# A change to a kernel

A Trainium2 kernel in raw Bass. Each change is traced through the code before it is run; then its result is given, and at the end why.

## The inputs

From the reference program:

~~~python
D_MODEL = 1024
BATCH = 1
SEQ = 512
DEPTH = 1
CHUNK = 64
D_MIX = D_MODEL
RET_WIDTH = D_MIX // 2
RET_HEADS = 4
RET_HEAD_DIM = RET_WIDTH // RET_HEADS
POOL_WIDTH = D_MIX - RET_WIDTH
POOL_WINDOWS = (2, 4, 8, 16)
POOL_GROUPS = len(POOL_WINDOWS)
POOL_GROUP_WIDTH = POOL_WIDTH // POOL_GROUPS
D_IN = 4 * RET_WIDTH + POOL_WIDTH
ROPE_BASE = 10000.0
N_EXPERTS = 32
TOP_K = 4
D_FF_EXPERT = D_MODEL
SWIGLU_LIMIT = 7.0
SWIGLU_ALPHA = 1.702
MOE_BLOCK = 128
EPS = 1e-6
kernel_name = "hybrid_retention_pool_moe_block"
_drawn_inputs = setup_inputs
def setup_inputs(seed: int = 0) -> dict:
    key = jax.random.key(seed)
    ks = jax.random.split(key, 16)
    f32 = jnp.float32
    L, E, D, F = DEPTH, N_EXPERTS, D_MODEL, D_FF_EXPERT
    return {
        "x": jax.random.normal(ks[0], (BATCH, SEQ, D), f32),
        "norm_mix_w": 1.0 + 0.02 * jax.random.normal(ks[1], (L, D), f32),
        "w_in": jax.random.normal(ks[2], (L, D, D_IN), f32) * D ** -0.5,
        "ret_norm_w": 1.0 + 0.02 * jax.random.normal(ks[3], (L, RET_WIDTH), f32),
        "w_pool": jax.random.normal(ks[4], (L, POOL_GROUPS, POOL_GROUP_WIDTH, POOL_GROUP_WIDTH), f32) * POOL_GROUP_WIDTH ** -0.5,
        "pool_scale": 1.0 + 0.02 * jax.random.normal(ks[5], (L, POOL_WIDTH), f32),
        "w_out": jax.random.normal(ks[6], (L, D_MIX, D), f32) * D_MIX ** -0.5,
        "norm_ffn_w": 1.0 + 0.02 * jax.random.normal(ks[7], (L, D), f32),
        "w_router": jax.random.normal(ks[8], (L, D, E), f32) * D ** -0.5,
        "b_router": 0.01 * jax.random.normal(ks[9], (L, E), f32),
        "w_gu": jax.random.normal(ks[10], (L, E, D, 2 * F), f32) * D ** -0.5,
        "b_gu": 0.02 * jax.random.normal(ks[11], (L, E, 2 * F), f32),
        "w_down": jax.random.normal(ks[12], (L, E, F, D), f32) * F ** -0.5,
        "b_down": 0.02 * jax.random.normal(ks[13], (L, E, D), f32),
        "norm_final_w": 1.0 + 0.02 * jax.random.normal(ks[14], (D,), f32),
    }
def setup_inputs(seed=0):
    import zlib
    import numpy as np
    out = dict(_drawn_inputs(seed))
    spreads = {}
    factors = {'ret_norm_w': 3.325, 'b_gu': 6.197, 'b_down': 7.044, 'norm_final_w': 2.87}
    for name, (base, spread) in spreads.items():
        noise = np.random.default_rng([zlib.crc32(name.encode()), seed]).standard_normal(out[name].shape)
        drawn = base * np.exp(spread * noise) if base else spread * noise
        out[name] = __import__('jax').numpy.asarray(drawn.astype(out[name].dtype))
    for name, factor in factors.items():
        out[name] = (out[name] * factor).astype(out[name].dtype)
    return out
~~~

## The kernel

This version passes the check below. Parts that the changes do not touch are left out, as marked.

~~~python
# ... lines 1 to 3 stand in the diff
ALU = mybir.AluOpType
ACT = mybir.ActivationFunctionType
AX_X = mybir.AxisListType.X
F32 = mybir.dt.float32
BF16 = mybir.dt.bfloat16
F16 = mybir.dt.float16
I32 = mybir.dt.int32
U32 = mybir.dt.uint32
P = 128
CAP = 88
# ... lines 14 to 16 left out
LIMIT = 7.0
ALPHA = 1.702
CHUNK = 64
SCALE_X = 16.0
SCALE_W = 32.0
# ... lines 22 to 27 stand in the diff
    E = w_router.shape[2]
    F = w_down.shape[2]
    NT = S // P
    KD = D // P
    W = w_in.shape[2] // 5
    H = W // P
    NF = 2 * F // P
# ... lines 35 to 38 left out
    GU_CH = KD
    DN_CH = F // P // 2
    CH = GU_CH + DN_CH
    RAW = CH // 2
    SLOTS = RAW + 2
    SLOT = 2 * F
    GB = 4
    PER = NF // GB
    assert D == F and W == 512 and H == 4 and NT == 4 and GU_CH == 8 and S == 512 and PER * CAP <= 512 and CAP <= P - E
    x_kept = nc.dram_tensor("x_kept", [S, D], F32, kind="Internal").ap()
    planes = nc.dram_tensor("planes", [ROWS_K, D], F32, kind="Internal").ap()
    nothing = nc.dram_tensor("nothing", [1, P], F32, kind="Internal").ap()
    with ExitStack() as ctx:
        def sb(name, shape, dt=F32):
            return ctx.enter_context(nc.sbuf_tensor(name, shape, dt))
        def sem(name):
            return ctx.enter_context(nc.semaphore(name))
        ring = sb("ring", [P, CH, SLOT])
# ... lines 57 to 62 left out
        reg_h = region(KD * S)
        reg_vg = region(2048 + 2048 + 2560)
        reg_d = region(2048)
        reg_r = region(2048)
        reg_p = region(2112 + 1056 + 2048)
        hT = reg_h.bitcast(F16).rearrange("p (i k s) -> p i k s", i=2, k=KD)
        mixT = reg_h.bitcast(F16).rearrange("p (i k s) -> p i k s", i=2, k=KD)
# ... lines 70 to 74 left out
        dec = reg_d.rearrange("p (h c) -> p h c", h=H)
# ... lines 76 to 85 left out
        bgu_raw = reg_p[0:64, 3168:5216]
        parts = reg_vg[:, 0:4096].bitcast(F16).rearrange("p (i t d) -> p i t d", i=2, t=NT)
        nf_row = reg_vg[:, 4096:5120]
        h2T = reg_d.rearrange("p (b k c) -> p b k c", b=2, k=KD)
# ... lines 90 to 97 stand in the diff
        of_kth = reg_p[:, 2816:3328].rearrange("p (t k e) -> p t k e", t=NT, k=TOP_K)
        BD = P - E
# ... lines 100 to 102 left out
        wgT = reg_d[:, 512:512 + S]
# ... lines 104 to 120 left out
        wr_sb = sb("wr_sb", [P, KD, E])
# ... lines 122 to 141 left out
        meta = sb("meta", [P, E, NT, 3], F16)
# ... lines 143 to 150 left out
        ps = ctx.enter_context(nc.psum_tensor("ps", [P, 8, 512], F32))
# ... lines 152 to 163 left out
        for first, order in ((0, wide), (4, turned)):
            for n, key in enumerate(order):
                bank_of[key], turn_of[key] = first + n % 4, n // 4
# ... lines 167 to 191 left out
        wpool_loaded = sem("wpool_loaded")
        router_loaded = sem("router_loaded")
# ... lines 194 to 199 stand in the diff
        std_ready = sem("std_ready")
        xn_ready = sem("xn_ready")
# ... lines 202 to 245 left out
        nf_loaded = sem("nf_loaded")
        counts_ready = sem("counts_ready")
# ... lines 248 to 254 stand in the diff
        gathered = sem("gathered")
        xT_ready = sem("xT_ready")
# ... lines 257 to 263 stand in the diff
        meta_done = sem("meta_done")
        meta_ready = sem("meta_ready")
        spare_placed = sem("spare_placed")
        kept_stored = [sem(f"kept_stored{i}") for i in range(2)]
        zeroed = sem("zeroed")
        kept_loaded = [sem(f"kept_loaded{t}") for t in range(NT)]
# ... lines 270 to 276 stand in the diff
        tail_loaded = sem("tail_loaded")
        wg_turned = sem("wg_turned")
# ... lines 279 to 293 left out
        def win_half(a, half):
            return a[..., half * KD * W // 2:(half + 1) * KD * W // 2]
# ... lines 296 to 310 left out
        def raw_slot(h, q, c):
            if isinstance(h, int) and nth(2 * h + q, c) < CH:
                return phase(c)
            return (CH * q + c + 6) % SLOTS
        def loaded(h, q, c):
            if isinstance(h, int) and nth(2 * h + q, c) < CH:
                return 16 * (nth(2 * h + q, c) // RAW + 1)
            if raw_slot(h, q, c) < RAW:
                return 48 * h + 16 * ((CH * q + c - DN_CH - CH - 2) // SLOTS + 3)
            return 48 * h + 16 * ((CH * q + c - DN_CH - CH) // SLOTS + 1)
# ... lines 321 to 324 left out
        def nth(s, c):
            return CH * s + c - DN_CH
# ... lines 327 to 334 left out
        def act_high(act, slot, r):
            return act.activation(split_of(slot)[:, 0, :], raw(r), ACT.Copy, scale=SCALE_W)
        def dve_low(dve, slot, r):
            return dve.scalar_tensor_tensor(split_of(slot)[:, 1, :], raw(r), SCALE_W,
                                            split_of(slot)[:, 0, :], ALU.mult, ALU.subtract)
        MISC = ps[:, 6:8, :]
        GU = ps[:, 0:4, 0:PER * CAP]
        YT = ps[:, 4:6, 0:4 * CAP]
        ROWS = ps[0:CAP, 4:6, :]
        def pe_gather(pe, i):
            for d in range(KD):
                o = (MISC if i == 0 else YT)[:, d // 4, (d % 4) * CAP:(d % 4 + 1) * CAP]
                for t in range(NT):
                    mm = pe.matmul(o, parts[:, i, t, d * P:(d + 1) * P], onehot[:, t, :],
# ... lines 349 to 355 left out
        def pe_meta(pe, e):
            for t in range(NT):
                mm = pe.matmul(MISC[0:CAP, 1, 4 * CAP:4 * CAP + 3], onehot[:, t, :],
                               meta[:, bass.ds(e, 1), t, :].rearrange("p a c -> p (a c)"),
                               start=(t == 0), stop=(t == NT - 1), skip_group_check=True)
            return mm
# ... lines 362 to 368 stand in the diff
                    pe.matmul(GU[:, b, j * CAP:(j + 1) * CAP], bgu_parts[:, gu_cols(b, j)],
                              own[:, bass.ds(e, 1)].to_broadcast([P, CAP]), start=(j == 0), stop=False,
                              skip_group_check=True)
        def pe_gu(pe, slot, q, k, b):
            for j in range(PER):
                mm = product(pe, GU[:, b, j * CAP:(j + 1) * CAP], split_of(slot), gu_cols(b, j), xT[:, q], k,
                             False, k == KD - 1)
            return mm
        def pe_down(pe, slot, f):
            w = split_of(slot)
            for half in range(2):
                col = (f % 2) * D + half * 512
                for n, (i, j) in enumerate(((0, 0), (0, 1), (1, 0))):
                    mm = pe.matmul(ROWS[:, half, :], actT[:, j, f, :], w[:, i, col:col + 512], start=f == 0 and n == 0,
                                   stop=f == KD - 1 and n == 2, skip_group_check=True)
            return mm
        def dve_onehot(dve, e, first_rank):
            return dve.tensor_tensor(
                onehot, ranks[:, bass.ds(first_rank, CAP)].unsqueeze(1).to_broadcast([P, NT, CAP]),
                rank1[:, bass.ds(e, 1), :].rearrange("p a t -> p (a t)").unsqueeze(2).to_broadcast([P, NT, CAP]),
                ALU.is_equal)
        def act_xT(act, q, i):
            src = (MISC if i == 0 else YT)[:, :, 0:4 * CAP]
            return act.activation(xT[:, q, i].rearrange("p (a k) c -> p a (k c)", a=2), src, ACT.Copy)
        def act_slots(act, e, b, rows):
            act.activation(slot_meta[0:CAP, bass.ds(e, 1), 0:2].rearrange("p a c -> p (a c)"),
                           MISC[0:CAP, 1, 4 * CAP:4 * CAP + 2], ACT.Copy,
                           scale=1.0 / (SCALE_A * SCALE_W * SCALE_G), accum_out=slot_gate[0:CAP, bass.ds(e, 1)])
            return act.activation(rows, MISC[0:CAP, 1, 4 * CAP + 2:4 * CAP + 3], ACT.Identity,
                                  bias=no_row[0:CAP, :])
        def pool_scatter(pool, rows):
            return pool.indirect_dma_start(out=planes,
# ... lines 401 to 422 stand in the diff
            eng.wait_ge(counts_ready, 1)
# ... lines 424 to 445 left out
        def _(sp):
            def load_x(t):
                sp.dma_start(x_sb[:, t, :], xt_d[:, t, :]).then_inc(x_loaded[t], 16)
            def load_win0(half):
                src = w_in[0, half * D // 2:(half + 1) * D // 2, 0:W].rearrange("(k p) c -> p k c", p=P)
                dst = win_half(win(0), half).rearrange("p (k c) -> p k c", k=KD // 2)
# ... lines 452 to 458 left out
            for c in range(1, 5):
# ... lines 460 to 465 left out
                sp.dma_start(win(c).rearrange("p (k c) -> p k c", k=KD), src).then_inc(win_loaded[c], 16)
                if c == 1:
                    sp.dma_start(reg_r[:, 0:1024], rope).then_inc(rope_loaded, 16)
                    sp.dma_start(reg_d, decay).then_inc(dec_loaded, 16)
# ... lines 470 to 473 left out
            def early(n):
                if n < GU_CH:
                    load_gu(sp, n, 0, n % RAW).then_inc(slot_loaded[n % RAW], 16)
                else:
                    load_gu(sp, n - GU_CH, 1, n % RAW).then_inc(slot_loaded[n % RAW], 16)
            def chunk(h, q, c):
                s = 2 * h + q
                slot = raw_slot(h, q, c)
                if isinstance(h, int) and nth(s, c) < CH + 2:
                    i = nth(s, c) - CH
                    sp.wait_ge(kept_stored[i], 32)
                    sp.wait_ge(xn2_ready, 2 * i + 2)
                else:
                    sp.wait_ge(low_ready, nth(s, c) - SLOTS + 1)
                ins = load_gu(sp, c, s, slot) if c < GU_CH else load_dn(sp, c - GU_CH, s - 1, slot)
# ... lines 489 to 506 left out
            for i in range(2):
                sp.dma_start(bgu_raw[32 * i:32 * i + E, :], b_gu[0]).then_inc(bgu_loaded, 16)
# ... lines 509 to 525 left out
            for c in range(DN_CH + 2, CH):
                chunk(0, 1, c)
            with sp.Fori(1, E // 2) as h:
                for q in range(2):
                    for c in range(CH):
                        chunk(h, q, c)
            for j in range(DN_CH):
                slot = raw_slot(E // 2, 0, j)
                sp.wait_ge(low_ready, nth(E, j) - SLOTS + 1)
                load_dn(sp, j, E - 1, slot).then_inc(slot_loaded[slot], 16)
            most = most_slots(sp)
            def last_split():
                sp.wait_ge(low_ready, CH * E)
            def one(e, b, n):
                for c in range(CH):
                    if c >= RAW:
                        sp.wait_ge(more["low"], CH * (n - 1) + c - RAW + 1)
                    ins = load_gu(sp, c, e, c % RAW) if c < GU_CH else load_dn(sp, c - GU_CH, e, c % RAW)
# ... lines 544 to 548 left out
            def rest():
# ... lines 550 to 553 left out
                for i in range(2 * NT):
                    t, k = i // 2, 2 * (i % 2)
                    sp.wait_ge(low_ready, nth(E, DN_CH + i) - SLOTS + 1)
# ... lines 557 to 564 left out
        def _(pool):
# ... lines 566 to 568 left out
            pool.tensor_tensor(win_half(win_split(1)[:, 1], 1), win_half(win(1), 1), win_half(win_split(1)[:, 0], 1),
                               ALU.subtract).then_inc(win_pool_low, 1)
            pool.wait_ge(rw_loaded, 16)
            for t in range(NT):
                pool.wait_ge(silu_ready, t + 1)
                pool.tensor_tensor(gate_sb[:, t, :], gate_sb[:, t, :], rw_sb, ALU.mult).then_inc(gate_ready, 1)
            step = 0
            pool.wait_ge(pad_ready, 1)
            for n, g in enumerate(reversed(range(H))):
# ... lines 578 to 582 left out
                while w < WINDOWS[g]:
                    dst = psum_a if src is not psum_a else psum_b
                    pool.tensor_tensor(dst[:, w:PADS + S], src[:, w:PADS + S], src[:, 0:PADS + S - w], ALU.add)\
# ... lines 586 to 591 left out
                pool.tensor_tensor(src[:, PADS:2 * PADS], src[:, PADS:2 * PADS], corr[:, g, :], ALU.mult)\
                    .then_inc(window_ready, 1)
            pool.wait_ge(small_loaded, 16)
            pool.wait_ge(window_ready, H)
# ... lines 596 to 601 stand in the diff
                    pool.wait_ge(scattered, 16 * e)
                pool.wait_ge(row_ready, 2 * e + 2)
# ... lines 604 to 609 left out
            def one(e, b, n):
                pool.wait_ge(more["meta"], n)
                pool.tensor_tensor(pool_pad[0:64, :], no_row[0:64, :], no_row[0:64, :], ALU.add)                    .then_inc(more["pad"], 1)
# ... lines 613 to 625 left out
        def _(act):
# ... lines 627 to 634 left out
            def root(width, n):
# ... lines 636 to 638 left out
                act.activation(std[:, r, 0:width], ss[:, r, 0:width], ACT.Sqrt, bias=eps_t[:, :], scale=1.0 / n)\
# ... lines 640 to 646 left out
            def turned_h(t):
                act.wait_ge(x_turned, t + 1)
                for i in range(2):
                    act.activation(hT[:, 0, 4 * i:4 * i + 4, t * P:(t + 1) * P],
                                   bank(("x", t, i)).rearrange("p (k c) -> p k c", k=4), ACT.Copy, scale=SCALE_X)\
                        .then_inc(h_high, 1)
            def high_win(c):
# ... lines 654 to 659 left out
                for half in (0, 1):
                    if c == 1 and half == 1:
                        act.activation(win_half(win(c), half), win_half(win(c), half), ACT.Copy, scale=SCALE_W)\
                            .then_inc(win_scaled, 1)
                        act.wait_ge(win_scaled, 1)
                        act.activation(win_half(win_split(c)[:, 0], half), win_half(win(c), half), ACT.Copy)\
                            .then_inc(win_high, 1)
                        continue
                    act.activation(win_half(win_split(c)[:, 0], half), win_half(win(c), half), ACT.Copy,
                                   scale=SCALE_W).then_inc(win_high, 1)
            def high_win0(half):
                act.wait_ge(win_loaded[0] if half else win0_loaded, 16)
                act.activation(win_half(win_split(0)[:, 0], half), win_half(win(0), half), ACT.Copy,
                               scale=SCALE_W).then_inc(win_high, 1)
# ... lines 674 to 684 left out
            def qk(n):
                act.wait_ge(qk_turned, n + 1)
                act.activation(qk_tile(0, n), bank(("qk", n)).rearrange("p (h c) -> p h c", h=H), ACT.Copy, scale=SCALE_X)\
                    .then_inc(qk_high, 1)
            def gate_sig(t):
                act.wait_ge(z_done, 8 + t + 1)
                act.activation(gate_sb[:, t, :], bank(("z", 8 + t)), ACT.Sigmoid, scale=UNSCALE).then_inc(sig_gate, 1)
# ... lines 692 to 703 left out
            def high_wout(half, piece):
# ... lines 705 to 709 left out
                act.activation(wout_piece(wout_split(half)[:, 0], piece), wout_piece(wout(half), piece), ACT.Copy,
                               scale=SCALE_W).then_inc(wout_high, 1)
            high_win(4)
            for t, (half, piece) in enumerate(((1, 0), (1, 1), (0, 0), (0, 1))):
                high_wout(half, piece)
                act.wait_ge(z_done, 12 + t + 1)
                ins = act.activation(v_sb[:, t, :], bank(("z", 12 + t)), ACT.Copy, scale=UNSCALE)
                free(ins, ("z", 12 + t))
            for h in range(H):
# ... lines 719 to 728 left out
                ins = act.activation(pT[:, H - 1 - h, PADS:PADS + S], bank(("z", 16 + h)), ACT.Copy, scale=UNSCALE)
                free(ins, ("z", 16 + h))
            for h in range(H):
                act.wait_ge(mix_turned, h + 1)
                act.wait_ge(z_done, 20)
                act.activation(mixT[:, 0, h, :], bank(("mix", h)), ACT.Copy, scale=SCALE_X).then_inc(mix_high, 1)
            act.wait_ge(scale_made, 1)
            for n, g in enumerate(reversed(range(H))):
                act.wait_ge(pool_done, n + 1)
                act.activation(mixT[:, 0, H + g, :], bank(("pool", n)), ACT.Copy, scale=ps_w[:, g:g + 1])\
# ... lines 739 to 747 left out
            def high_part(t):
                act.wait_ge(xn2_ready, t + 1)
                act.activation(parts[:, 0, t, :], xn2[:, t % 2], ACT.Copy, scale=SCALE_X).then_inc(hi_ready, 1)
            def turned_h2(t):
# ... lines 752 to 754 left out
                for i in range(2):
                    ins = act.activation(h2T[:, t % 2, 4 * i:4 * i + 4, :].rearrange("p k c -> p (k c)"),
                                         bank(("h2", t, i)), ACT.Copy)
                    free(ins, ("h2", t, i))
            def high(h, q, c):
                r = raw_slot(h, q, c)
                act.wait_ge(slot_loaded[r], loaded(h, q, c))
                act.wait_ge(chunk_used, nth(2 * h + q, c) - RAW + 1)
# ... lines 763 to 769 left out
            for t in range(NT):
                norm2(t)
                high_part(t)
                if t == 0:
                    first_high(3)
# ... lines 775 to 780 stand in the diff
            for t in range(NT):
                act.wait_ge(top_ready, t + 1)
# ... lines 783 to 798 left out
            def finish_rows(e, done, first=False):
                act.wait_ge(chunk_used, done)
                act.wait_ge(meta_ready, e + 1)
                if first:
                    act.wait_ge(pad_cleared, 2)
                else:
# ... lines 805 to 815 stand in the diff
                high(h, q, 0)
# ... lines 817 to 824 stand in the diff
                high(h, q, 4)
                act_high_part(s - 1)
# ... lines 827 to 840 left out
            columns(1, 1, 1)
            high(0, 1, 3)
# ... lines 843 to 850 stand in the diff
            high(0, 1, 8)
            columns(2, 0, 1)
# ... lines 853 to 855 left out
            stage(1, 0, first=True)
            stage(1, 1)
            with act.Fori(2, E // 2 - 1) as h:
                stage(h, 0)
# ... lines 860 to 866 stand in the diff
            high(E // 2, 0, 1)
# ... lines 868 to 870 left out
            act.activation(wgT, ps[:, 0, :], ACT.Copy).then_inc(wgT_ready, 1)
            act.wait_ge(pad_cleared, 2)
            act.wait_ge(chunk_used, CH * E)
            for half in range(2):
                act_row(act, half, y_last, 1.0 / (SCALE_A * SCALE_W)).then_inc(row_ready, 1)
# ... lines 876 to 879 left out
            def one(e, b, n):
                def more_high(c):
                    act.wait_ge(more_loaded[c % RAW], 32 * n - 32 + 16 * (c // RAW) + 16)
                    if c >= RAW:
                        act.wait_ge(more["used"], CH * (n - 1) + c - RAW + 1)
# ... lines 885 to 888 left out
                act.wait_ge(more["meta_done"], n)
# ... lines 890 to 898 stand in the diff
                act.wait_ge(more["used"], CH * n)
                act.wait_ge(more["meta"], n)
                for half in range(2):
                    ins = act_row(act, half, y_row, slot_gate[0:CAP, E:E + 1])
                ins.then_inc(more["row"], 1)
# ... lines 904 to 910 stand in the diff
            def rest():
# ... lines 912 to 919 left out
        def _(pe):
            pe.wait_ge(small_loaded, 16)
            def turn_x(t):
                pe.wait_ge(xn_ready, t + 1)
                for k in range(KD):
# ... lines 925 to 929 left out
            def z(n):
# ... lines 931 to 935 left out
                half_k(n, c, range(KD)).then_inc(z_done, 1)
            def half_k(n, c, ks):
                for k in ks:
                    for step, (i, j) in enumerate(((0, 0), (0, 1), (1, 0))):
# ... lines 940 to 944 left out
                        mm = pe.matmul(bank(("z", n)), lhsT, rhs, start=(k == 0 and step == 0),
                                       stop=(k == KD - 1 and step == 2))
# ... lines 947 to 1030 left out
            def project(m):
                t, half = m // 2, m % 2
                take(pe, ("out", m))
                for n in range(KD):
                    k = n if n < H else H + KD - 1 - n
# ... lines 1036 to 1039 left out
                    for step, (i, j) in enumerate(((0, 0), (0, 1), (1, 0))):
                        mm = pe.matmul(bank(("out", m)), mixT[:, i, k, t * P:(t + 1) * P], w[:, j, col:col + 512],
                                       start=(n == 0 and step == 0), stop=(n == KD - 1 and step == 2))
                mm.then_inc(out_done, 1)
            def turn_h2(t):
                pe.wait_ge(xn2_ready, t + 1)
                for k in range(KD):
# ... lines 1047 to 1051 left out
            def route(t):
# ... lines 1053 to 1056 left out
                for k in range(KD):
                    mm = pe.matmul(bank(("log", t, 0))[:, 0:E], h2T[:, t % 2, k, :], wr_sb[:, k, :],
                                   start=(k == 0), stop=(k == KD - 1))
# ... lines 1060 to 1098 left out
            def gate_up(s, q, k, c):
                pe.wait_ge(low_ready, nth(s, c) + 1)
                for b in range(GB):
                    mm = pe_gu(pe, phase(c), q, k, b)
                mm.then_inc(chunk_used, 1)
            def down(s, j, c):
                pe.wait_ge(low_ready, nth(s, c) + 1)
                for f in (2 * j, 2 * j + 1):
                    mm = pe_down(pe, phase(c), f)
# ... lines 1108 to 1113 stand in the diff
                    gate_up(s, q, k, k)
                if not last:
# ... lines 1116 to 1120 left out
                for k in range(5, KD):
# ... lines 1122 to 1128 left out
                for j in range(DN_CH):
                    down(s, j, GU_CH + j)
# ... lines 1131 to 1140 left out
            gate_up(0, 0, 7, DN_CH + 7)
            pe.wait_ge(meta_ready, 1)
# ... lines 1143 to 1148 stand in the diff
                gate_up(1, 1, k, k)
            gather(2, 1)
# ... lines 1151 to 1156 left out
            for j in range(DN_CH):
                down(1, j, GU_CH + j)
# ... lines 1159 to 1162 left out
                stage(2 * h + 1, 1)
            stage(E - 2, 0, more_meta=False)
# ... lines 1165 to 1170 stand in the diff
            most = most_slots(pe)
            pe.wait_ge(row_ready, 2 * E - 2)
# ... lines 1173 to 1179 left out
            def one(e, b, n):
                pe.wait_ge(more["onehot"], n)
# ... lines 1182 to 1186 left out
                for k in range(KD):
                    pe.wait_ge(more["low"], CH * (n - 1) + k + 1)
                    for i in range(GB):
                        mm = pe_gu(pe, k % RAW, 0, k, i)
                    mm.then_inc(more["used"], 1)
                pe.wait_ge(more["act"], n)
                for j in range(DN_CH):
                    pe.wait_ge(more["low"], CH * (n - 1) + GU_CH + j + 1)
                    for f in (2 * j, 2 * j + 1):
                        mm = pe_down(pe, (GU_CH + j) % RAW, f)
                    mm.then_inc(more["used"], 1)
                pe.wait_ge(more["stored"], 16 * n)
            def skip(n):
                pe.sem_inc(more["gathered"], 2)
                pe.sem_inc(more["meta_done"], 1)
                pe.sem_inc(more["used"], CH)
# ... lines 1203 to 1218 left out
        def _(dve):
# ... lines 1220 to 1224 left out
            def inverse_root(r, width, n):
                dve.wait_ge(ss_ready, r + 1)
                v, y, w = var[:, r, 0:width], rstd[:, r, 0:width], nwt[:, 0:width]
                step(dve.tensor_scalar(v, ss[:, r, 0:width], 1.0 / n, EPS, ALU.mult, ALU.add))
                dve.wait_ge(std_ready, r + 1)
                step(dve.reciprocal(y, std[:, r, 0:width]))
                step(dve.tensor_tensor(w, y, y, ALU.mult))
                step(dve.scalar_tensor_tensor(w, w, -0.5, v, ALU.mult, ALU.mult))
                step(dve.scalar_tensor_tensor(y, w, 1.5, y, ALU.add, ALU.mult))
            dve.memset(eps_t[:, :], EPS).then_inc(eps_made, 1)
            def low_h(t):
                for i in range(2):
                    dve.wait_ge(h_high, 2 * t + i + 1)
                    ins = dve.scalar_tensor_tensor(
                        hT[:, 1, 4 * i:4 * i + 4, t * P:(t + 1) * P],
                        bank(("x", t, i)).rearrange("p (k c) -> p k c", k=4), SCALE_X,
                        hT[:, 0, 4 * i:4 * i + 4, t * P:(t + 1) * P], ALU.mult, ALU.subtract)
# ... lines 1242 to 1244 left out
            def low_win(c, half):
                dve.wait_ge(win_high, 2 * c + half + 1)
                dve.scalar_tensor_tensor(win_half(win_split(c)[:, 1], half), win_half(win(c), half), SCALE_W,
                                         win_half(win_split(c)[:, 0], half), ALU.mult, ALU.subtract).then_inc(win_low, 1)
            def first_norm(t):
# ... lines 1250 to 1252 left out
                dve.scalar_tensor_tensor(xn1[:, t % 2], x_sb[:, t, :], rstd[:, t, 0:1], nm_row,
                                         ALU.mult, ALU.mult).then_inc(xn_ready, 1)
# ... lines 1255 to 1268 left out
            def rotate(n):
# ... lines 1270 to 1284 left out
                dve.tensor_tensor(dst, dst, tmp, ALU.add).then_inc(rot_ready, 1)
# ... lines 1286 to 1325 left out
            dve.tensor_scalar(ps_w[:, :], ps_w[:, :], SCALE_X, None, ALU.mult).then_inc(scale_made, 1)
# ... lines 1327 to 1350 left out
            def pooled(n):
# ... lines 1352 to 1354 left out
                dve.scalar_tensor_tensor(pT[:, g, PADS:PADS + S], s[:, PADS:PADS + S], 1.0 / WINDOWS[g],
                                         pT[:, g, PADS:PADS + S], ALU.mult, ALU.subtract).then_inc(pooled_ready, 1)
# ... lines 1357 to 1369 left out
            def pool_low(n):
# ... lines 1371 to 1373 left out
                free(dve.scalar_tensor_tensor(mixT[:, 1, H + g, :], bank(("pool", n)), ps_w[:, g:g + 1],
                                              mixT[:, 0, H + g, :], ALU.mult, ALU.subtract), ("pool", n))
# ... lines 1376 to 1381 left out
            def residual(t):
                for half in range(2):
# ... lines 1384 to 1386 left out
                    ins = dve.scalar_tensor_tensor(xs, bank(("out", m)), UNSCALE, xs, ALU.mult, ALU.add)
# ... lines 1388 to 1391 left out
            def normed(t):
# ... lines 1393 to 1395 left out
                dve.scalar_tensor_tensor(xn2[:, t % 2], x_sb[:, t, :], rstd[:, 8 + t, 0:1], nf_row,
                                         ALU.mult, ALU.mult).then_inc(xn2_ready, 1)
            def low_part(t):
                dve.wait_ge(hi_ready, t + 1)
                dve.scalar_tensor_tensor(parts[:, 1, t, :], xn2[:, t % 2], SCALE_X, parts[:, 0, t, :],
                                         ALU.mult, ALU.subtract).then_inc(parts_ready, 1)
                dve.wait_ge(parts_ready, t + 1)
            def low(h, q, c):
                dve.wait_ge(high_ready, nth(2 * h + q, c) + 1)
                dve_low(dve, phase(c), raw_slot(h, q, c)).then_inc(low_ready, 1)
            def choose(t):
# ... lines 1407 to 1409 left out
                ins = dve.tensor_tensor(logit[:, t, :], bank(("log", t, 0))[:, 0:E], br_sb[:, :], ALU.add)
# ... lines 1411 to 1417 left out
                step(dve.tensor_reduce(chosen[:, t, :], is_kth[:, t].rearrange("p k e -> p e k"), AX_X, ALU.add))
                dve.tensor_copy(chosen_b[:, t, :], chosen[:, t, :]).then_inc(chosen_ready, 1)
                dve.tensor_scalar(negmax[:, t:t + 1], top8[:, t, 0:1], -1.0, None, ALU.mult).then_inc(top_ready, 1)
            for n in range(3):
                low(0, 0, DN_CH + n)
            for t in range(NT):
                if t == NT - 1:
                    dve.memset(late[64:P, :], 0.0)
                    dve.wait_ge(bgu_high, 1)
                    dve.scalar_tensor_tensor(bgu_parts[32:64, :], bgu_raw[32:64, :], SCALE_W, bgu_parts[32:64, :],
                                             ALU.mult, ALU.subtract).then_inc(bgu_ready, 1)
# ... lines 1429 to 1442 left out
            step(dve.scalar_tensor_tensor(rank1[:, :, :].rearrange("p e t -> p t e"),
                                          pos[:, 0:NT * E].rearrange("p (t e) -> p t e", t=NT), 1.0,
                                          chosen[:, :, :], ALU.add, ALU.mult))
# ... lines 1446 to 1453 left out
            def gates_and_meta():
# ... lines 1455 to 1457 left out
                step(dve.tensor_tensor(gates[:, :, :], expo[:, :, :], einv[:, :].unsqueeze(2).to_broadcast([P, NT, TOP_K]),
                                       ALU.mult))
                step(dve.tensor_tensor(of_kth, is_kth, gates[:, :, :].unsqueeze(3).to_broadcast(every), ALU.mult))
                step(dve.tensor_reduce(gdense, of_kth.rearrange("p t k e -> p t e k"), AX_X, ALU.add))
                step(dve.tensor_scalar(meta[:, :, :, 0], gdense.rearrange("p t e -> p e t"), SCALE_G, None, ALU.mult))
                step(dve.scalar_tensor_tensor(meta[:, :, :, 1], gdense.rearrange("p t e -> p e t"), SCALE_G,
                                              meta[:, :, :, 0], ALU.mult, ALU.subtract))
                kth = of_kth[:, :, 0, :]
                step(dve.scalar_tensor_tensor(kth, is_kth[:, :, 2, :], 2.0, is_kth[:, :, 1, :], ALU.mult, ALU.add))
                step(dve.scalar_tensor_tensor(kth, is_kth[:, :, 3, :], 3.0, kth, ALU.mult, ALU.add))
                step(dve.scalar_tensor_tensor(meta[:, :, :, 2], kth.rearrange("p t e -> p e t"), float(S),
                                              token.unsqueeze(1).to_broadcast([P, E, NT]), ALU.mult, ALU.add))
                dve.sem_inc(routed, 1)
            def last_gates():
# ... lines 1472 to 1474 left out
                step(dve.tensor_tensor(wg[:, :, 0:CAP], wg[:, :, 0:CAP], gdense[:, :, E - 1].unsqueeze(2).to_broadcast([P, NT, CAP]), ALU.mult))
                dve.sem_inc(routed, 1)
            def taken(e, done, first=False):
# ... lines 1478 to 1493 stand in the diff
            def next_onehot(e):
                dve.wait_ge(meta_done, e)
                dve_onehot(dve, e, 0).then_inc(onehot_ready, 1)
# ... lines 1497 to 1506 stand in the diff
                low(h, q, 4)
# ... lines 1508 to 1511 left out
                if last:
                    taken(s, nth(s, GU_CH))
                    low(h, q, 10)
                    low(h, q, 11)
                else:
                    low(h, q, 10)
                    taken(s, nth(s, GU_CH))
# ... lines 1519 to 1526 left out
            low(0, 1, 2)
# ... lines 1528 to 1536 stand in the diff
            act_low_part(0)
# ... lines 1538 to 1540 left out
            taken(1, nth(1, GU_CH))
# ... lines 1542 to 1545 left out
                stage(h, 0)
                stage(h, 1)
# ... lines 1548 to 1554 stand in the diff
            low(E // 2, 0, 2)
            low(E // 2, 0, 3)
            def one(e, b, n):
                dve_onehot(dve, e, b * CAP).then_inc(more["onehot"], 1)
                for c in range(GU_CH):
# ... lines 1560 to 1573 stand in the diff
                    dve.wait_ge(more["high"], CH * (n - 1) + c + 1)
                    dve_low(dve, c % RAW, c % RAW).then_inc(more["low"], 1)
# ... lines 1576 to 1582 stand in the diff
            most = most_slots(dve)
            done = steps[0]
            def rest():
                steps[0] = done
                dve.wait_ge(tail_loaded, 32)
                def add_planes(t):
                    step(dve.tensor_tensor(total[:, t, :], total[:, t, :], pair(2 * t)[:, 0, :], ALU.add))
                    step(dve.tensor_tensor(total[:, t, :], total[:, t, :], pair(2 * t)[:, 1, :], ALU.add))
                    dve.wait_ge(pair_loaded[2 * t + 1], 16)
                    step(dve.tensor_tensor(total[:, t, :], total[:, t, :], pair(2 * t + 1)[:, 0, :], ALU.add))
                def add_last(t):
                    for half in range(2):
                        dve.wait_ge(bias_done, 2 * t + half + 1)
                        xs = total[:, t, half * 512:(half + 1) * 512]
                        dve.tensor_tensor(xs, ps[:, 2 * t + half, :], xs, ALU.add).then_inc(acc_ready, 1)
                def finish(t):
                    inverse_root(12 + t, 1, D)
                    dve.scalar_tensor_tensor(total[:, t, :], total[:, t, :], rstd[:, 12 + t, 0:1], fin_w,
                                             ALU.mult, ALU.mult).then_inc(out_ready, 1)
# ... lines 1602 to 1612 left out
def shape_constants(seq):
    import numpy as np
# ... lines 1615 to 1621 left out
    rope = (np.concatenate([cc, sn], 1) * UNSCALE).astype(np.float32)
# ... lines 1623 to 1625 left out
    for h in range(4):
        log_g = np.log1p(-np.exp2(-5.0 - h))
        heads.append(np.where(seen, np.exp(log_g * np.abs(n - m)), 0.0) * P ** -0.5 / SCALE_X ** 2)
# ... lines 1629 to 1644 left out
def kernel(**inputs):
    import numpy as _np
    import concourse.bacc as _bacc
    from concourse import mybir as _mybir
    from concourse.bass_utils import run_bass_kernel_spmd as _run
# ... lines 1650 to 1663 left out
~~~

## The check

Each version is built for the chip and then run in the instruction-level simulator with its race detector on. The run must end, and the outputs must be finite and agree with the reference within bounds. A version can fail by a data race, a semaphore race, a deadlock, NaN or inf, wrong values, a read of memory that it has not written, or a refusal by the build. The simulator fills memory that was never written with NaN and refuses most reads of bytes that still belong to an earlier tile.

## Change 1, to the kernel above

~~~diff
--- before.py
+++ after.py
@@ -1,3 +1,4 @@
+import math
 from contextlib import ExitStack
 import concourse.bass as bass
 from concourse import mybir
@@ -22,6 +23,8 @@
 SCALE_A = 64.0
 SCALE_G = 1024.0
 UNSCALE = 1.0 / (SCALE_X * SCALE_W)
+SILU_MAX = ALPHA * LIMIT / (1.0 + math.exp(-ALPHA * LIMIT))
+ACT_SCALE = SCALE_A * UNSCALE / ALPHA
 def build_program(nc, x, norm_mix_w, w_in, ret_norm_w, w_pool, pool_scale, w_out, norm_ffn_w, w_router,
                   b_router, w_gu, b_gu, w_down, b_down, norm_final_w, rope, decay, small, zeros, out):
     _, S, D = x.shape
@@ -90,8 +93,7 @@
         xn2 = reg_r.rearrange("p (b c) -> p b c", b=2)
         xT = reg_h[:, 0:2 * KD * CAP].bitcast(F16).rearrange("p (q i k c) -> p q i k c", q=2, i=2, k=KD)
         actT = reg_h[:, 1408:1408 + KD * CAP].bitcast(F16).rearrange("p (i k c) -> p i k c", i=2, k=KD)
-        gub = reg_h[:, 2112:2112 + NF * CAP].rearrange("p (b h c) -> p b h c", b=GB, h=2)
-        sig = reg_d[:, 1024:1024 + KD * CAP].rearrange("p (b c) -> p b c", b=GB)
+        gub = reg_h[:, 2112:2112 + NF * CAP].rearrange("p (h b c) -> p h b c", h=2, b=2)
         y_row = reg_p[:, 1024:2048]
         onehot = reg_p[:, 2048:2048 + NT * CAP // 2].bitcast(F16).rearrange("p (t c) -> p t c", t=NT)
         is_kth = reg_p[:, 2304:2816].rearrange("p (t k e) -> p t k e", t=NT, k=TOP_K)
@@ -194,6 +196,7 @@
         bgu_loaded = sem("bgu_loaded")
         rw_loaded = sem("rw_loaded")
         consts_made = sem("consts_made")
+        bgu_shifted = sem("bgu_shifted")
         bgu_high = sem("bgu_high")
         bgu_ready = sem("bgu_ready")
         ss_ready = sem("ss_ready")
@@ -248,7 +251,6 @@
         slot_loaded = [sem(f"slot_loaded{s}") for s in range(SLOTS)]
         high_ready = sem("high_ready")
         low_ready = sem("low_ready")
-        act32_ready = sem("act32_ready")
         ah_ready = sem("ah_ready")
         chunk_used = sem("chunk_used")
         onehot_ready = sem("onehot_ready")
@@ -257,7 +259,6 @@
         gu_taken = sem("gu_taken")
         glu_ready = sem("glu_ready")
         prod_ready = sem("prod_ready")
-        sig_ready = sem("sig_ready")
         act_ready = sem("act_ready")
         row_ready = sem("row_ready")
         meta_made = sem("meta_made")
@@ -270,7 +271,7 @@
         pair_loaded = [sem(f"pair_loaded{i}") for i in range(2 * NT)]
         scattered = sem("scattered")
         more = {k: sem(f"more_{k}") for k in ("high", "low", "used", "onehot", "gathered", "xT",
-                                              "glu", "lin", "prod", "sig", "act32", "ah", "act",
+                                              "glu", "lin", "prod", "ah", "act",
                                               "row", "stored", "meta_done", "meta", "pad")}
         more_loaded = [sem(f"more_loaded{s}") for s in range(RAW)]
         passed = sem("passed")
@@ -362,7 +363,8 @@
         def every_other(first):
             return slice(first, first + 2 * P - 1, 2)
         def gu_cols(b, j):
-            return every_other(F * (j // 2) + 2 * b * P + j % 2)
+            f = PER * (b % 2) + j
+            return every_other(F * (b // 2) + 2 * (f // 2) * P + f % 2)
         def pe_bias(pe, e):
             for b in range(GB):
                 for j in range(PER):
@@ -401,22 +403,19 @@
                                            out_offset=bass.IndirectOffsetOnAxis(ap=rows, axis=0),
                                            in_=y_row[0:SCAT, :], in_offset=None,
                                            bounds_check=ROWS_K - 1, oob_is_err=False)
-        LIM = LIMIT / UNSCALE
-        def dve_glu(dve):
-            return dve.tensor_scalar(gub[:, :, 0], GU[:, :, 0:2 * CAP], LIM, UNSCALE, ALU.min, ALU.mult)
+        def act_parts(i):
+            return actT[:, i].rearrange("p (b j) c -> p b (j c)", b=2)
+        def act_glu(act):
+            return act.activation(gub[:, 0], GU[:, 0:2, :], ACT.Silu, scale=ALPHA * UNSCALE)
         def dve_lin(dve):
-            return dve.tensor_scalar(gub[:, :, 1], GU[:, :, 2 * CAP:4 * CAP], LIM, -LIM, ALU.min, ALU.max)
+            return dve.tensor_scalar(gub[:, 1], GU[:, 2:4, :], (1.0 + LIMIT) / UNSCALE, (1.0 - LIMIT) / UNSCALE,
+                                     ALU.min, ALU.max)
         def dve_prod(dve):
-            return dve.scalar_tensor_tensor(gub[:, :, 1], gub[:, :, 1], 1.0 / UNSCALE, gub[:, :, 0], ALU.add, ALU.mult)
-        def dve_act32(dve):
-            return dve.scalar_tensor_tensor(gub[:, :, 1], gub[:, :, 1], SCALE_A * UNSCALE, sig, ALU.mult, ALU.mult)
+            return dve.scalar_tensor_tensor(gub[:, 1], gub[:, 0], SILU_MAX, gub[:, 1], ALU.min, ALU.mult)
         def act_ah(act):
-            return act.activation(actT[:, 0].rearrange("p (b j) c -> p b (j c)", b=GB), gub[:, :, 1], ACT.Copy)
+            return act.activation(act_parts(0), gub[:, 1], ACT.Copy, scale=ACT_SCALE)
         def dve_al(dve):
-            return dve.tensor_tensor(actT[:, 1].rearrange("p (b j) c -> p b (j c)", b=GB), gub[:, :, 1],
-                                     actT[:, 0].rearrange("p (b j) c -> p b (j c)", b=GB), ALU.subtract)
-        def act_sig(act):
-            return act.activation(sig, gub[:, :, 0], ACT.Sigmoid, scale=ALPHA)
+            return dve.scalar_tensor_tensor(act_parts(1), gub[:, 1], ACT_SCALE, act_parts(0), ALU.mult, ALU.subtract)
         def act_row(act, half, rows, scale):
             return act.activation(rows[0:CAP, half * 512:(half + 1) * 512], ROWS[:, half, :], ACT.Copy, scale=scale)
         def most_slots(eng):
@@ -596,6 +595,8 @@
             pool.tensor_copy(slot_row[64:SCAT, :], no_row[64:SCAT, :].to_broadcast([SCAT - 64, E]))\
                 .then_inc(spare_placed, 1)
             pool.tensor_copy(more_row[64:SCAT, :], no_row[64:SCAT, :]).then_inc(spare_placed, 1)
+            pool.wait_ge(bgu_loaded, 32)
+            pool.tensor_scalar(bgu_raw[:, F:2 * F], bgu_raw[:, F:2 * F], 1.0, None, ALU.add).then_inc(bgu_shifted, 1)
             pool.wait_ge(zeroed, 16 * TOP_K)
             def add_rows(e):
                 if e:
@@ -775,6 +776,7 @@
                 turned_h2(t)
                 if t == 1:
                     act.wait_ge(bgu_loaded, 32)
+                    act.wait_ge(bgu_shifted, 1)
                     act.activation(bgu_parts[0:64, :], bgu_raw, ACT.Copy, scale=SCALE_W).then_inc(bgu_high, 1)
             first_high(4)
             first_high(5)
@@ -805,11 +807,13 @@
                     act.wait_ge(scattered, 16 * e)
                 for half in range(2):
                     act_row(act, half, y_row, slot_gate[0:CAP, bass.ds(e, 1)]).then_inc(row_ready, 1)
-            def sigmoid(e):
-                act.wait_ge(glu_ready, e + 1)
-                act_sig(act).then_inc(sig_ready, 1)
+            def glu(e, done, first=False):
+                act.wait_ge(chunk_used, done)
+                if not first:
+                    act.wait_ge(prod_ready, e)
+                act_glu(act).then_inc(glu_ready, 1)
             def act_high_part(e):
-                act.wait_ge(act32_ready, e + 1)
+                act.wait_ge(prod_ready, e + 1)
                 act_ah(act).then_inc(ah_ready, 1)
             def stage(h, q, first=False, last=False):
                 s = 2 * h + q
@@ -817,8 +821,8 @@
                 columns(s, q, 0)
                 if not last:
                     slots(s)
+                glu(s - 1, nth(s - 1, GU_CH))
                 high(h, q, 1)
-                sigmoid(s - 1)
                 high(h, q, 2)
                 high(h, q, 3)
                 finish_rows(s - 2, nth(s, 0), first)
@@ -843,8 +847,8 @@
             high(0, 1, 4)
             columns(1, 1, 0)
             slots(1)
+            glu(0, GU_CH, first=True)
             high(0, 1, 5)
-            sigmoid(0)
             high(0, 1, 6)
             high(0, 1, 7)
             act_high_part(0)
@@ -860,7 +864,7 @@
                 stage(h, 1)
             stage(E // 2 - 1, 0)
             stage(E // 2 - 1, 1, last=True)
-            sigmoid(E - 1)
+            glu(E - 1, nth(E - 1, GU_CH))
             high(E // 2, 0, 0)
             finish_rows(E - 2, nth(E, 0))
             act_high_part(E - 1)
@@ -890,9 +894,9 @@
                 act_slots(act, E, b, more_row[0:CAP, :]).then_inc(more["meta"], 1)
                 for c in range(GU_CH):
                     more_high(c)
-                act.wait_ge(more["glu"], n)
-                act_sig(act).then_inc(more["sig"], 1)
-                act.wait_ge(more["act32"], n)
+                act.wait_ge(more["used"], CH * (n - 1) + GU_CH)
+                act_glu(act).then_inc(more["glu"], 1)
+                act.wait_ge(more["prod"], n)
                 act_ah(act).then_inc(more["ah"], 1)
                 for c in range(GU_CH, CH):
                     more_high(c)
@@ -904,7 +908,7 @@
                 act.wait_ge(more["stored"], 16 * n)
             def skip(n):
                 act.sem_inc(more["high"], CH)
-                for k in ("meta", "sig", "ah"):
+                for k in ("meta", "glu", "ah"):
                     act.sem_inc(more[k], 1)
                 act.sem_inc(more["row"], 1)
                 act.sem_inc(more["xT"], 2)
@@ -1108,6 +1112,7 @@
                 mm.then_inc(chunk_used, 1)
             def stage(s, q, last=False, more_meta=True):
                 pe.wait_ge(gu_taken, s)
+                pe.wait_ge(glu_ready, s)
                 pe_bias(pe, s)
                 pe.wait_ge(xT_ready, 2 * s + 2)
                 for k in range(4):
@@ -1143,6 +1148,7 @@
             make_meta(1)
             gather(1, 0)
             pe.wait_ge(gu_taken, 1)
+            pe.wait_ge(glu_ready, 1)
             pe_bias(pe, 1)
             pe.wait_ge(xT_ready, 4)
             for k in range(7):
@@ -1165,6 +1171,7 @@
             stage(E - 1, 1, last=True)
             pe.wait_ge(routed, 2)
             pe.wait_ge(gu_taken, E)
+            pe.wait_ge(glu_ready, E)
             for t in range(NT):
                 mm = pe.transpose(ps[:, 0, t * P:(t + 1) * P], wg[:, t, :], ident)
             mm.then_inc(wg_turned, 1)
@@ -1478,16 +1485,11 @@
                 dve.wait_ge(chunk_used, done)
                 if not first:
                     dve.wait_ge(act_ready, e)
-                dve_glu(dve).then_inc(glu_ready, 1)
                 dve_lin(dve).then_inc(gu_taken, 1)
             def multiplied(e):
                 dve.wait_ge(glu_ready, e + 1)
                 dve.wait_ge(gu_taken, e + 1)
                 dve_prod(dve).then_inc(prod_ready, 1)
-            def activated(e):
-                dve.wait_ge(prod_ready, e + 1)
-                dve.wait_ge(sig_ready, e + 1)
-                dve_act32(dve).then_inc(act32_ready, 1)
             def act_low_part(e):
                 dve.wait_ge(ah_ready, e + 1)
                 dve_al(dve).then_inc(act_ready, 1)
@@ -1497,10 +1499,9 @@
             def stage(h, q, last=False):
                 s = 2 * h + q
                 low(h, q, 0)
+                low(h, q, 1)
                 multiplied(s - 1)
-                low(h, q, 1)
                 low(h, q, 2)
-                activated(s - 1)
                 low(h, q, 3)
                 if not last:
                     next_onehot(s + 1)
@@ -1528,9 +1529,8 @@
             taken(0, GU_CH, first=True)
             low(0, 1, 3)
             low(0, 1, 4)
+            low(0, 1, 5)
             multiplied(0)
-            low(0, 1, 5)
-            activated(0)
             low(0, 1, 6)
             next_onehot(2)
             low(0, 1, 7)
@@ -1548,7 +1548,6 @@
             stage(E // 2 - 1, 0)
             stage(E // 2 - 1, 1, last=True)
             multiplied(E - 1)
-            activated(E - 1)
             low(E // 2, 0, 0)
             act_low_part(E - 1)
             low(E // 2, 0, 1)
@@ -1560,14 +1559,10 @@
                     dve.wait_ge(more["high"], CH * (n - 1) + c + 1)
                     dve_low(dve, c % RAW, c % RAW).then_inc(more["low"], 1)
                 dve.wait_ge(more["used"], CH * (n - 1) + GU_CH)
-                dve_glu(dve).then_inc(more["glu"], 1)
                 dve_lin(dve).then_inc(more["lin"], 1)
                 dve.wait_ge(more["glu"], n)
                 dve.wait_ge(more["lin"], n)
                 dve_prod(dve).then_inc(more["prod"], 1)
-                dve.wait_ge(more["prod"], n)
-                dve.wait_ge(more["sig"], n)
-                dve_act32(dve).then_inc(more["act32"], 1)
                 dve.wait_ge(more["ah"], n)
                 dve_al(dve).then_inc(more["act"], 1)
                 for c in range(GU_CH, CH):
@@ -1576,7 +1571,7 @@
                 dve.wait_ge(more["stored"], 16 * n)
             def skip(n):
                 dve.sem_inc(more["low"], CH)
-                for k in ("onehot", "glu", "lin", "prod", "act32", "act"):
+                for k in ("onehot", "lin", "prod", "act"):
                     dve.sem_inc(more[k], 1)
             def last_activated():
                 dve.wait_ge(act_ready, E)
~~~

### Trace

1. Hunks in order.
- Import and constants: `SILU_MAX`, `ACT_SCALE`.
- Views: `gub` becomes `(h b c)` with h=2, b=2 over the same 1408 words at 2112; `sig` (`reg_d`) goes.
- Semaphores: `bgu_shifted` is added; `act32_ready`, `sig_ready`, `more["sig"]` and `more["act32"]` go.
- `gu_cols`: columns per PSUM bank 0 to 3 are remapped.
- Helpers: `act_glu` (Silu, banks 0-1), `dve_lin` (banks 2-3), `dve_prod`, `act_ah` and `dve_al` are rewritten.
- Pool: adds 1.0 to `bgu_raw[:, F:2F]`. ACT: waits `bgu_shifted`.
- ACT: `glu` replaces `sigmoid` and moves earlier in the stages. PE: three `glu_ready` waits. DVE: `activated` and `dve_glu` go and `multiplied` moves. The `more` path and `skip` follow suit.

2. Shapes. NF = 16, so `gub` holds 16*88 = 1408 words and c = 352. `gub[:, 0]` is [P,2,352]. `GU[:, 0:2, :]` is [P,2,PER*CAP] = [P,2,352]. `act_parts(i)` splits 8 x 88 into b=2, j=4, giving [P,2,352]. All operands of the five helpers agree.

3. Does `gu_cols` still place unit f where `actT` expects it? Old: bank b, j gave half j//2 and f = 2b + j%2, column `2*b*P + j%2`. New: f = 4*(b%2)+j, half b//2, column `F*(b//2) + 2*(f//2)*P + f%2`. For b=0, j=3: f=3, column 257, which is the old b=1, j=1. For b=3, j=3: f=7, column F+769, the old b=3, j=3 column. `act_parts` numbers f = 4b+j. `pe_bias` and `pe_gu` share the function, so bias and product agree. Each bank still opens with `start=(j == 0)`; the later j find cleared bits and overwrite, as the Trainium skill's PSUM page describes for disjoint columns.

4. Arithmetic. Old: min(g,7)*sigmoid(1.702*min(g,7)) times (clip(l,±7)+1) times 64. New: Silu(ALPHA*g) = ALPHA*g*sigmoid(ALPHA*g). This exceeds `SILU_MAX` exactly when g > 7; for negative g it is small and below the cap, so `ALU.min` equals the clamp. The linear half carries l+1 in units of 1/UNSCALE, clipped to (1+7) and (1-7), which equals clip(l)+1. The factor `SCALE_A*UNSCALE/ALPHA` removes ALPHA and the 512. The largest value is about 64*7*8 = 3584, inside fp16. Values match.

5. Is the +1 applied once, to both the high and low bias parts? `bgu_raw` has copies on rows 0-31 and 32-63, and Pool shifts all 64 rows after `pool.wait_ge(bgu_loaded, 32)`, which is both DMAs in full. ACT waits `bgu_shifted` before making `bgu_parts[0:64]`. DVE reads `bgu_raw[32:64]` after `bgu_high`, so Pool, ACT, DVE are chained. `of_kth` overlaps `bgu_raw` at words 3168-3328, but its printed writes are in `gates_and_meta`. That function's call site is left out; it needs gates from the choices of all four t, and the bias low part is issued at the start of t = NT-1.

6. Can the Pool wait block? Before it Pool has the window sums and the small copies; after it, `zeroed` and the scatters, which need `row_ready`. The waits guarding the `b_gu` load are left out; nothing printed makes that load depend on a scatter. The Pool operand is fp32 SBUF, legal for GpSimd, and no PSUM is touched.

7. Who reads PSUM, and when may PE overwrite it? For expert s-1 ACT reads banks 0-1 and DVE banks 2-3, so the two never share a bank. PE's stage s has `pe.wait_ge(gu_taken, s)` and `pe.wait_ge(glu_ready, s)` before `pe_bias`. Stage 1 waits for 1 on both. The final transposes into bank 0 wait for E on both. Both readers are covered.

8. Are the `done` counts right? `nth(s,c)` = 12s + c - 4. Expert 0's eight chunks give 8 = `GU_CH`, used by `glu(0, GU_CH, first=True)`. Expert 1 occupies 8 to 15, and `nth(1, 8)` = 16. Expert 31 gives 376. Each is the count after the expert's last gate/up chunk, and it matches `taken`.

9. `gub` reuse. ACT writes half 0 for e after `prod_ready >= e`, so the product of e-1 has read it. DVE `dve_lin` writes half 1 after `act_ready >= e`, which follows `dve_al` and hence `act_ah` of e-1. `dve_prod` waits `glu_ready` and `gu_taken` at e+1. `act_ah` waits `prod_ready` e+1; `dve_al` waits `ah_ready`. For e=0, words 2112-3520 were `mixT`; `chunk_used >= 8` comes from PE after its projections. Some neighbours of `reg_h` are in left-out lines, so another tenant cannot be excluded there; the printed ones, `xT` and `actT`, end at 2112.

10. `actT` reuse. Does the lost `act32_ready` wait matter? In stage s, `finish_rows(s - 2, nth(s, 0))` precedes `act_high_part(s-1)` on ACT and waits for the down chunks of s-2. The tail has `finish_rows(E - 2, nth(E, 0))` before `act_high_part(E - 1)`. The order holds.

11. Deadlock in the middle. ACT's `glu(s-1)` now stands before `high(h, q, 1)`. That high itself waits `chunk_used >= nth(s,1) - 5` = 12s - 8, and `nth(s-1, 8)` = 12s - 8: the same threshold. Its other wait, `prod_ready >= s-1`, is met by `multiplied(s-2)` in DVE stage s-1 after lows 0 and 1, which ACT fed in its own stage s-1. DVE's `multiplied(s-1)` now follows `low(h, q, 1)`, whose high is issued right after `glu`.

12. Can PE's `glu_ready` wait close a cycle through `columns(s, q, 0)` or `slots(s)`, which ACT runs first? PE's printed order is the waits, `pe_bias`, `xT_ready` 2s+2, then gate/up. The `xT_ready` wait already needs those columns, so their gather was issued before. `slots(s)` already preceded `high(..., 1)`, which gate/up k=1 needs; with no meta product printed between, meta s was made earlier. For stage 1, `make_meta(1)` and `gather(1, 0)` stand above the wait. No cycle.

13. Tail. `glu(E - 1, 376)` needs `prod_ready >= 31`, given by `multiplied(30)` in the last DVE stage. `multiplied(E - 1)` then waits 32, which ACT supplies before `high(E // 2, 0, 0)`. It proceeds.

14. `more` path. For n=1 ACT waits `used >= 8`, fires `glu` 1; DVE waits `glu` 1 and `lin` 1; ACT waits `prod` 1, then `ah`; DVE then fires `act` 1, which PE awaits before its downs. So the next `pe_bias` follows both GU reads. In `skip`, `glu` moved to ACT's list and left DVE's, and `lin`, `prod`, `act` stay with DVE: one incrementer per semaphore on both paths. Half 0 is free at n=1, since `act_high_part(E-1)` had waited `prod_ready` E.

15. `ACT.Silu` is a new function here. The Trainium skill's ScalarE page lists `Silu` among the activation functions; it also warns that a function missing from the active table set gives garbage, and says that a back-end pass normally places the load. PSUM input, immediate scale and fp32 SBUF output have the same form as the replaced Sigmoid. Whether the simulator evaluates Silu is not settled by any printed line; this is the residual risk.

16. Weighing: the algebra, column map, bank split, counts and both paths close. The riskiest new access is ACT's read of banks 0-1 against PE's next `pe_bias`; `pe.wait_ge(glu_ready, s)` closes it. The forecast is a pass, with Silu support and unseen `reg_h` tenants as the remaining doubt.

Verdict before the run: it passes the check (chance of passing: 82 in 100).

### Result

The version passed the check. It also gave the right result on a Trainium2 chip.

## Why change 1 passed

A near version failed with a data race:

~~~text
PsumBankConflict: PSUM bank conflict (core 0): Activation READ(ps) and the earlier DVE READ(ps) both use PSUM bank 0, partitions 0-31, and nothing orders them: the earlier instruction is DVE instruction #259 and engine Activation is only synchronized with DVE instructions through #252.
[cut]
~~~

From that version to this one:

~~~diff
--- before.py
+++ after.py
@@ -94,5 +94,5 @@
         xT = reg_h[:, 0:2 * KD * CAP].bitcast(F16).rearrange("p (q i k c) -> p q i k c", q=2, i=2, k=KD)
         actT = reg_h[:, 1408:1408 + KD * CAP].bitcast(F16).rearrange("p (i k c) -> p i k c", i=2, k=KD)
-        gub = reg_h[:, 2112:2112 + NF * CAP].rearrange("p (b h c) -> p b h c", b=GB, h=2)
+        gub = reg_h[:, 2112:2112 + NF * CAP].rearrange("p (h b c) -> p h b c", h=2, b=2)
         y_row = reg_p[:, 1024:2048]
         onehot = reg_p[:, 2048:2048 + NT * CAP // 2].bitcast(F16).rearrange("p (t c) -> p t c", t=NT)
@@ -364,5 +364,6 @@
             return slice(first, first + 2 * P - 1, 2)
         def gu_cols(b, j):
-            return every_other(F * (j // 2) + 2 * b * P + j % 2)
+            f = PER * (b % 2) + j
+            return every_other(F * (b // 2) + 2 * (f // 2) * P + f % 2)
         def pe_bias(pe, e):
             for b in range(GB):
@@ -403,17 +404,17 @@
                                            in_=y_row[0:SCAT, :], in_offset=None,
                                            bounds_check=ROWS_K - 1, oob_is_err=False)
+        def act_parts(i):
+            return actT[:, i].rearrange("p (b j) c -> p b (j c)", b=2)
         def act_glu(act):
-            return act.activation(gub[:, :, 0], GU[:, :, 0:2 * CAP], ACT.Silu, scale=ALPHA * UNSCALE)
+            return act.activation(gub[:, 0], GU[:, 0:2, :], ACT.Silu, scale=ALPHA * UNSCALE)
         def dve_lin(dve):
-            return dve.tensor_scalar(gub[:, :, 1], GU[:, :, 2 * CAP:4 * CAP], (1.0 + LIMIT) / UNSCALE,
-                                     (1.0 - LIMIT) / UNSCALE, ALU.min, ALU.max)
+            return dve.tensor_scalar(gub[:, 1], GU[:, 2:4, :], (1.0 + LIMIT) / UNSCALE, (1.0 - LIMIT) / UNSCALE,
+                                     ALU.min, ALU.max)
         def dve_prod(dve):
-            return dve.scalar_tensor_tensor(gub[:, :, 1], gub[:, :, 0], SILU_MAX, gub[:, :, 1], ALU.min, ALU.mult)
+            return dve.scalar_tensor_tensor(gub[:, 1], gub[:, 0], SILU_MAX, gub[:, 1], ALU.min, ALU.mult)
         def act_ah(act):
-            return act.activation(actT[:, 0].rearrange("p (b j) c -> p b (j c)", b=GB), gub[:, :, 1], ACT.Copy,
-                                  scale=ACT_SCALE)
+            return act.activation(act_parts(0), gub[:, 1], ACT.Copy, scale=ACT_SCALE)
         def dve_al(dve):
-            return dve.scalar_tensor_tensor(actT[:, 1].rearrange("p (b j) c -> p b (j c)", b=GB), gub[:, :, 1], ACT_SCALE,
-                                            actT[:, 0].rearrange("p (b j) c -> p b (j c)", b=GB), ALU.mult, ALU.subtract)
+            return dve.scalar_tensor_tensor(act_parts(1), gub[:, 1], ACT_SCALE, act_parts(0), ALU.mult, ALU.subtract)
         def act_row(act, half, rows, scale):
             return act.activation(rows[0:CAP, half * 512:(half + 1) * 512], ROWS[:, half, :], ACT.Copy, scale=scale)
~~~

The change lets ACT and DVE read an expert's gate/up result from PSUM with no wait between them: ACT runs `act_glu` once `chunk_used` reaches its count, and DVE runs `dve_lin` on the same count. That is safe only if the two reads use different banks. `act_glu` reads `GU[:, 0:2, :]`, banks 0 and 1; `dve_lin` reads `GU[:, 2:4, :]`, banks 2 and 3. `gu_cols` makes this true by putting the gate half in `b // 2 == 0` and the linear half in the other two banks.

In the near version the reads were `GU[:, :, 0:2 * CAP]` and `GU[:, :, 2 * CAP:4 * CAP]`: disjoint columns, but both in all four banks. Its message names an Activation read and a DVE read of bank 0, partitions 0-31, unordered; no other read of `ps` differs between the two versions, so these two are the pair. The rule is in the message and in the Trainium skill's PSUM page: two engines on one bank and quadrant collide, reads against reads included, also at disjoint columns.

The earlier kernel also read all four banks from DVE, but there both `dve_glu` and `dve_lin` ran on DVE and `act_sig` read only `gub`. PE's overwrite is held by `pe.wait_ge(gu_taken, s)` and `pe.wait_ge(glu_ready, s)`.

The trace in hindsight. The forecast was right. Step 7 decided it: ACT on banks 0-1, DVE on banks 2-3, and both semaphores before `pe_bias`; step 3 supplied the column map it needs.

Step 9 is false where it says "the printed ones, `xT` and `actT`, end at 2112": `hT` and `mixT` are printed too and cover all of `reg_h`, 8 * 512 = 4096 words. The step itself orders `mixT` before `gub` by `chunk_used`, so its finding stands.

Steps 5 and 6 rested partly on left-out lines (the call of `gates_and_meta`, the waits before the `b_gu` load), and step 9 on unseen tenants of `reg_h`; the pass settles these for the simulator. Step 15 is false where it gives the PSUM input the same form as the replaced Sigmoid: `act_sig` read `gub`, which is in SBUF. Its doubt about Silu is settled by the simulator's pass and by the right result on the chip.

To carry over. When a change moves one of two PSUM reads to another engine with no wait between them, check that the two reads share no bank in the same partitions, since disjoint columns are not enough. Then check that the matmul that overwrites those banks waits for both readers.
